# A change to a kernel

A Trainium2 kernel in raw Bass. Each change is traced through the code before it is run; then its result is given, and at the end why.

## The inputs

From the reference program:

~~~python
D_MODEL = 1024
BATCH = 1
SEQ = 1024
DEPTH = 1
HEAD_DIM = 64
N_Q_HEADS = 16
N_KV_HEADS = 4
Q_PER_KV = N_Q_HEADS // N_KV_HEADS
ATTN_WIDTH = N_Q_HEADS * HEAD_DIM
KV_WIDTH = N_KV_HEADS * HEAD_DIM
DILATED_PATTERNS = ((128, 1), (512, 4), (2048, 16))
ATTN_BLOCK = 128
ROPE_THETA = 10000.0
SSM_HEADS = 16
SSM_HEAD_DIM = 64
SSM_WIDTH = SSM_HEADS * SSM_HEAD_DIM
SSM_STATE = 128
SSM_GROUPS = 2
SSM_HEADS_PER_GROUP = SSM_HEADS // SSM_GROUPS
BC_WIDTH = SSM_GROUPS * SSM_STATE
CONV_WIDTH = 4
CONV_CHANNELS = SSM_WIDTH + 2 * BC_WIDTH
SSD_CHUNK = 128
DT_MIN = 0.001
DT_MAX = 0.1
A_INIT_MIN = 1.0
A_INIT_MAX = 16.0
MIX_WIDTH = ATTN_WIDTH + SSM_WIDTH
IN_SPLITS = (
    ATTN_WIDTH,
    ATTN_WIDTH + KV_WIDTH,
    ATTN_WIDTH + 2 * KV_WIDTH,
    ATTN_WIDTH + 2 * KV_WIDTH + CONV_CHANNELS,
    ATTN_WIDTH + 2 * KV_WIDTH + CONV_CHANNELS + SSM_WIDTH,
)
IN_PROJ_COLS = IN_SPLITS[-1] + SSM_HEADS
D_FF = 2816
MACARON_WEIGHT = 0.5
NORM_EPS = 1e-6
~~~

The reference program's inputs, by name, type and shape:

~~~text
x: float32 [1, 1024, 1024]
positions: int32 [1, 1024]
ffn1_pre_norm: float32 [1, 1024]
ffn1_w_gate: float32 [1, 1024, 2816]
ffn1_w_up: float32 [1, 1024, 2816]
ffn1_w_down: float32 [1, 2816, 1024]
ffn1_post_norm: float32 [1, 1024]
mix_pre_norm: float32 [1, 1024]
w_in: float32 [1, 1024, 4112]
conv_w: float32 [1, 4, 1536]
conv_b: float32 [1, 1536]
dt_bias: float32 [1, 16]
a_log: float32 [1, 16]
d_skip: float32 [1, 16]
ssm_norm: float32 [1, 1024]
w_out: float32 [1, 2048, 1024]
mix_post_norm: float32 [1, 1024]
ffn2_pre_norm: float32 [1, 1024]
ffn2_w_gate: float32 [1, 1024, 2816]
ffn2_w_up: float32 [1, 1024, 2816]
ffn2_w_down: float32 [1, 2816, 1024]
ffn2_post_norm: float32 [1, 1024]
~~~

## The kernel

This version passes the check below. Parts that the changes do not touch are left out, as marked.

~~~python
from contextlib import ExitStack
import numpy as np
import concourse.bass as bass
from concourse import mybir
F32 = mybir.dt.float32
FR = mybir.dt.float32r
I32 = mybir.dt.int32
ALU = mybir.AluOpType
ACT = mybir.ActivationFunctionType
P = 128
S = 1024
D = 1024
KT = D // P
KH = KT // 2
# ... lines 15 to 32 left out
NORM_COLS = {"ffn1_pre": 0, "ffn1_post": 8, "mix_pre": 16, "mix_post": 24, "ffn2_pre": 32, "ffn2_post": 40}
# ... lines 34 to 43 left out
FFN_COUNTS = {"gu_in0": 32, "gu_in1": 32, "d_in0": 16 * FG, "d_in1": 16 * FG, "gu_hi": PLAIN, "gu_lo": PLAIN,
              "d_hi": FT, "d_lo": FT, "gu_mm": 2 * PLAIN, "gate": 2 * PLAIN, "up": 2 * PLAIN, "silu": 2 * PLAIN,
              "prod": 2 * PLAIN, "act_hi": 2 * FT, "act_lo": 2 * FT, "down_mm": 16 * FG, "acc": 16 * FG,
              "s_act": 16, "s_dve": 25, "g_in": 16 * SEVEN, "v1_in": 16 * SEVEN + 16, "v2_in": 16 * SEVEN, "t_raw": 4 * SEVEN, "t_hi": 7 * SEVEN,
              "t_lo": 7 * SEVEN, "seven": 7 * SEVEN, "s_out": 3 * SEVEN, "read": 11 * SEVEN}
def build(nc, a):
    with ExitStack() as ctx:
        sems = {}
        def sem(name):
            if name[:3] in ("f1_", "f2_"):
                name = "ff_" + name[3:]
            if name not in sems:
                sems[name] = ctx.enter_context(nc.semaphore(name))
            return sems[name]
# ... lines 58 to 60 left out
        def wait(eng, name, value):
            if not isinstance(value, int) or value > 0:
                eng.wait_ge(sem(name), value + (FFN_COUNTS[name[3:]] if name[:3] == "f2_" else 0))
        nh = at("norm_hi", 0, [P, KT, S], FR)
        nl = at("norm_lo", 32, [P, KT, S], FR)
        acc = at("acc", 64, [P, KT, S])
# ... lines 67 to 75 left out
        sq = at("squares", 180, [P, 2, S])
# ... lines 77 to 80 left out
        g_raw = at("gate_raw", 120, [P, 2, KH, P])
        v_lo = at("up_lo", 124, [P, 2, KH, P], FR)
        v_raw = at("up_raw", 124, [P, 2, KH, P])
        b_hi = at("plain_hi", 128, [P, 3, KH, P], FR)
        t3_hi = at("t3_hi", 134, [P, KH, P], FR)
        t_lo = at("t_lo", 136, [P, 4, KH, P], FR)
        t_raw = at("t_raw", 136, [P, 4, KH, P])
        g2_lo = at("gate_2_lo", 144, [P, KH, P], FR)
        t_hi = at("t_hi", 146, [P, 3, KH, P], FR)
        d3 = at("x_difference", 136, [P, KH, HALF])
        s1_hi = at("s1_hi", 196, [P, KH, HALF], FR)
        s1_lo = at("s1_lo", 206.75, [P, KH, HALF], FR)
        s1_raw = at("s1_raw", 206.75, [P, KH, HALF])
        s2_hi = at("s2_hi", 172, [P, KH, HALF], FR)
        s2_lo = at("s2_lo", 112, [P, KH, HALF], FR)
        s2_raw = at("s2_raw", 112, [P, KH, HALF])
        s4_hi = [at("s4_hi_a", 188, [P, 2, HALF], FR), at("s4_hi_b", 152, [P, 2, HALF], FR)]
        s4_lo = at("s4_lo", 214.75, [P, KH, HALF], FR)
        s4_raw = at("s4_raw", 214.75, [P, KH, HALF])
# ... lines 100 to 184 left out
        def past(t, name):
            per = {"in": 16 * KT // 2, "out": 16 * KT, "a_sq": 2 * KT, "a_sum": 2 * KT, "sum": KT - 1}.get(name, KT)
            return per * (1 if t == "t2" and name in ("hi", "lo", "sq", "sum") else 0)
# ... lines 188 to 192 left out
        class Plan:
            def __init__(self):
                self.steps, self.lines = {}, {}
            def add(self, engine, line, step, cost, *after):
                self.steps[step] = (engine, cost, [x for x in after if x])
                self.lines.setdefault((engine, line), []).append(step)
            def order(self, rank):
                done, free, end, order = dict.fromkeys(self.lines, 0), {}, {}, {}
                while True:
                    best = None
                    for (engine, line), todo in self.lines.items():
# ... lines 204 to 206 left out
                        after = self.steps[step][2]
                        if any(x not in end for x in after):
                            continue
                        ready = max([end[x] + 0.15 for x in after], default=0)
                        key = (round(max(free.get(engine, 0), ready), 3), rank.get((engine, line), 5), ready)
# ... lines 212 to 228 left out
        def rstd_act_rms(act, t, n, bank=6):
            act.wait_ge(sem("rstd_sum_cols"), RSTD[t])
            act.activation(rc0[:], psum[:, bank, 0:CH], ACT.Sqrt, bias=cols[:, EPSC:EPSC + 1], scale=1.0 / n)\
               .then_inc(sem("rstd_rms"), 1)
# ... lines 233 to 235 left out
        def rstd_act(act, t, n):
            rstd_act_rms(act, t, n)
# ... lines 238 to 250 left out
        def post_act(act, t, done, base):
            for h in range(NH2):
                for d in range(KT):
# ... lines 254 to 257 left out
                    act.activation(sqa[:, d % 4, :], acc[:, d, h * HALF:(h + 1) * HALF], ACT.Square)\
                       .then_inc(sem("turn_a_sq"), 1)
        def turn_sp(sp, t, src, dst, after=lambda k: None):
            sp.wait_ge(sem("turn_a_sum"), past(t, "a_sum") + 2 * KT)
            for k in range(KT):
                if k >= 2:
                    sp.wait_ge(sem("turn_x"), past(t, "x") + k - 1)
                    sp.dma_start(dst[k - 2], acc[:, k - 2, :]).then_inc(sem("turn_out"), 16)
                sp.dma_start(xs[:, k % 2, :], src[k]).then_inc(sem(f"turn_in{k % 2}"), 16)
                after(k)
            for k in range(KT - 2, KT):
                sp.wait_ge(sem("turn_x"), past(t, "x") + k + 1)
                sp.dma_start(dst[k], acc[:, k, :]).then_inc(sem("turn_out"), 16)
        scaled = [0]
        def turn_dve(v, t, post, pre, after=lambda k: None):
            def lo(k):
                v.wait_ge(sem("turn_hi"), past(t, "hi") + k + 1)
                v.scalar_tensor_tensor(out=nl[:, k, :], in0=acc[:, k, :], scalar=cols[:, pre + k:pre + k + 1],
                                       in1=nh[:, k, :].bitcast(F32), op0=ALU.mult, op1=ALU.subtract)\
                 .then_inc(sem("turn_lo"), 1)
            for k in range(KT):
                if post is not None:
                    scaled[0] += 1
                    v.wait_ge(sem("rstd_rb"), RSTD[t + "_post"])
                    v.tensor_tensor(acc[:, k, :], acc[:, k, :], rb[:], ALU.mult).then_inc(sem("turn_scaled"), 1)
                    v.wait_ge(sem("turn_scaled"), scaled[0])
                    v.wait_ge(sem(f"turn_in{k % 2}"), past(t, "in") + 16 * (k // 2 + 1))
                    v.scalar_tensor_tensor(out=acc[:, k, :], in0=acc[:, k, :], scalar=post[:, k:k + 1],
                                           in1=xs[:, k % 2, :], op0=ALU.mult, op1=ALU.add).then_inc(sem("turn_x"), 1)
                if pre is not None and k >= 1:
                    lo(k - 1)
                    after(k - 1)
            if pre is not None:
                lo(KT - 1)
                after(KT - 1)
        def add_turn_square(v, k):
            v.wait_ge(sem("turn_sq"), k + 1)
            wait(v, "turn_sum", k - 1)
            v.tensor_tensor(sqs[:], sqs[:], sq[:, k % 2, :], ALU.add).then_inc(sem("turn_sum"), 1)
        def turn_pe_cols(pe, t, k):
            pe.wait_ge(sem("turn_sq"), past(t, "sq") + k + 1)
            tile = sq[:, k % 2, :] if k else sqs[:]
            for c in range(CH):
                mm = pe.matmul(psum[:, 6, c:c + 1], tile[:, c * P:(c + 1) * P], ones[:, 0:1], start=(k == 0 and c == 0),
                               stop=(k == KT - 1 and c == CH - 1), skip_group_check=True)
            if k < KT - 1:
# ... lines 304 to 310 stand in the diff
                else:
# ... lines 312 to 317 stand in the diff
                after(k)
        LAST = FG - 2
        def at_tile(i, s, per, n):
            return per * 2 * i + per * (s - 2) + n
        def half(h):
            return slice(h * HALF, (h + 1) * HALF)
        def pair_of(ap, i, s):
            pairs = ap[s // 2 * 2:ap.shape[0]].rearrange("(r t) p ... -> r t p ...", t=2)
            return tile_of(pairs[:, s % 2], i)
        def g_in_sp(sp, p, tile):
            sp.dma_start(g_raw[:].rearrange("p a k c -> p (a k) c"), tile[:, 0]).then_inc(sem(p + "_g_in"), 16)
        def v_in_sp(sp, p, tile, n):
            sp.dma_start(v_raw[:, n], tile[:, 1, KH * n:KH * n + KH]).then_inc(sem(f"{p}_v{n + 1}_in"), 16)
# ... lines 331 to 335 left out
        def ffn_sp(sp, p, wgu, wd, src):
# ... lines 337 to 364 left out
            sp.dma_start(s1_raw[:], src[0:KH, :, half(0)].rearrange("k p s -> p k s")).then_inc(sem(p + "_v1_in"), 16)
# ... lines 366 to 370 left out
        def product_pe(pe, o, w_hi, w_lo, a_hi, a_lo, more=False):
            for k in range(KH):
                pe.matmul(o, w_hi[:, k, :], a_hi(k), start=(k == 0 and not more), stop=False, skip_group_check=more)
                pe.matmul(o, w_hi[:, k, :], a_lo(k), start=False, stop=False, skip_group_check=more)
                mm = pe.matmul(o, w_lo[:, k, :], a_hi(k), start=False, stop=(k == KH - 1), skip_group_check=more)
            return mm
        def seven_pe(pe, p, i, s, between=lambda: None, sums=False):
            def formed(n):
                if sums:
                    wait(pe, p + "_s_dve", n)
# ... lines 381 to 402 left out
            product_pe(pe, up, b_hi[:, 1], v_lo[:, 1], part(nh, KH, 1), part(nl, KH, 1), True)\
# ... lines 404 to 411 left out
            product_pe(pe, third, t_hi[:, 2], t_lo[:, 2], part(nh, KH, 0), part(nl, KH, 0), True)\
# ... lines 413 to 441 left out
                wait(pe, p + "_acc", 16 * i + u - 3)
                three(0, u % KT, u // KT)
                three(1, u % KT, u // KT).then_inc(sem(p + "_down_mm"), 1)
        def ffn_pe(pe, p, t):
            def pair(bank, slot, m, k, h):
                o, x = banks(bank), slice(h * HALF, (h + 1) * HALF)
                pe.matmul(o, guh[:, slot, m, k, :], nh[:, k, x], start=(k == 0), stop=False)
                pe.matmul(o, guh[:, slot, m, k, :], nl[:, k, x], start=False, stop=False)
# ... lines 450 to 457 stand in the diff
                        mm = pair(2 * h + m, 0, m, k, h)
            mm.then_inc(sem(p + "_gu_mm"), 2)
            if t == "t0":
                pe.wait_ge(sem("consts_in"), 16 * 4)
                rstd_pe_cols(pe, "turn_sum", KT - 1)
            wait(pe, p + "_gu_lo", 2)
            for k in range(KT):
                for m in range(2):
                    mm = pair(4 + m, 1, m, k, 0)
                if k == 2:
                    rstd_pe_rows(pe, t + "_pre", 6)
# ... lines 469 to 475 left out
            for h in range(NH2):
                wait(pe, p + "_act_lo", 3 + h)
                if h == 0:
                    pe.wait_ge(sem("rstd_rb"), RSTD[t + "_pre"])
# ... lines 480 to 498 left out
        def down_dve(v, p, i, first, last=False, t=None, between=lambda h, d: None):
            def square_sum(h, d):
                n = past(t, "a_sum") + h * KT + d
# ... lines 502 to 508 left out
            for h in range(NH2):
                for d in range(KT):
                    between(h, d)
                    u = 16 * i + 8 * h + d
                    a_, b_ = acc[:, d, h * HALF:(h + 1) * HALF], banks(4 + d % 4)
                    wait(v, p + "_down_mm", u + 1)
                    if first:
# ... lines 516 to 523 left out
        START = -1
        def gu_hi(act, p, n):
            wait(act, f"{p}_gu_in{n % 2}", 16 * (n // 2 + 1))
            if n >= 2:
                wait(act, p + "_seven", 7 * SEVEN)
            act.copy(guh[:, n % 2], gul_raw[:, n % 2]).then_inc(sem(p + "_gu_hi"), 1)
        def gu_lo(v, p, n):
            wait(v, p + "_gu_hi", n + 1)
            v.tensor_tensor(gul[:, n % 2], gul_raw[:, n % 2], guh[:, n % 2].bitcast(F32), ALU.subtract)\
             .then_inc(sem(p + "_gu_lo"), 1)
# ... lines 534 to 538 left out
        def d_lo(v, p, i, s):
            wait(v, p + "_d_hi", 2 * i + s + 1)
            v.tensor_tensor(wl[:, s], down_raw(i, s), wh[:, s].bitcast(F32), ALU.subtract).then_inc(sem(p + "_d_lo"), 1)
# ... lines 542 to 545 left out
        def ffn_act(act, p, t, pre):
            def gain(k):
                return cols[:, pre + k:pre + k + 1]
            def both_d_hi():
                for s in range(2):
                    d_hi(act, p, 0, s)
            def plain(u):
                s, h = u // 2, u % 2
                wait(act, p + "_gate", u + 1)
                wait(act, p + "_prod", u)
# ... lines 556 to 570 stand in the diff
            plain(2)
            wait(act, p + "_s_dve", 13)
            wait(act, p + "_gu_mm", 3)
            for k in range(KH):
                act.activation(nh[:, k, half(0)], d3[:, k, :], ACT.Copy, scale=gain(k)).then_inc(sem(p + "_s_act"), 1)
            plain(3)
            if t == "t0":
                act.wait_ge(sem("rope_step"), ROPE_STEPS + 16 * 2)
            for n in range(2):
# ... lines 580 to 648 left out
            for k in range(KH):
                act.activation(nh[:, k, half(0)], s1_raw[:, k, :], ACT.Copy, scale=gain(k)).then_inc(sem(p + "_s_act"), 1)
            gu_hi(act, p, 2)
            gu_hi(act, p, 3)
            for s in range(2):
                d_hi(act, p, TAIL, s)
            yield
        def ffn_dve(v, p, t, pre):
            def gain(k):
                return cols[:, pre + k:pre + k + 1]
            def plain(u, fill=lambda n: None):
                s, h = u // 2, u % 2
                x = half(h)
                b = (0, 2, 4, 0)[u]
                wait(v, p + "_gu_mm", u + 1)
                wait(v, p + "_silu", u)
                v.tensor_tensor(tg[:], banks(b), rb[:, x], ALU.mult).then_inc(sem(p + "_gate"), 1)
                wait(v, p + "_act_lo", u)
                v.tensor_tensor(tu[:], banks(b + 1), rb[:, x], ALU.mult).then_inc(sem(p + "_up"), 1)
                fill(0)
                wait(v, p + "_up", u + 1)
                wait(v, p + "_silu", u + 1)
                v.tensor_tensor(tu[:], ts[:], tu[:], ALU.mult).then_inc(sem(p + "_prod"), 1)
                fill(1)
                wait(v, p + "_act_hi", u + 1)
                v.tensor_tensor(actl[:, s, x], tu[:], acth[:, s, x].bitcast(F32), ALU.subtract).then_inc(sem(p + "_act_lo"), 1)
            def s1_sum(k):
                wait(v, p + "_s_act", k + 1)
# ... lines 677 to 701 stand in the diff
                wait(v, p + "_s_act", 7 + k)
                v.scalar_tensor_tensor(out=nl[:, k, half(0)], in0=d3[:, k, :], scalar=gain(k),
                                       in1=nh[:, k, half(0)].bitcast(F32), op0=ALU.mult, op1=ALU.subtract)\
                 .then_inc(sem(p + "_s_dve"), 1)
            plain(3)
            def s2_low():
                wait(v, p + "_s_act", 6)
                v.tensor_tensor(s2_lo[:], s2_raw[:], s2_hi[:].bitcast(F32), ALU.subtract).then_inc(sem(p + "_s_dve"), 1)
            def s1_low():
                wait(v, p + "_s_act", 5)
                v.tensor_tensor(s1_lo[:], s1_raw[:], s1_hi[:].bitcast(F32), ALU.subtract).then_inc(sem(p + "_s_dve"), 1)
            def s4_low(n):
                wait(v, p + "_s_act", 11 + n)
                v.tensor_tensor(s4_lo[:, 2 * n:2 * n + 2, :], s4_raw[:, 2 * n:2 * n + 2, :], s4_hi[n][:].bitcast(F32),
                                ALU.subtract).then_inc(sem(p + "_s_dve"), 1)
# ... lines 717 to 759 left out
            if t == "t2":
                v.wait_ge(sem("turn_out"), past("t2", "out") + 16 * KT)
            def prepare(h, d):
                {2: lambda: t3_sum(1, 0), 3: lambda: t2_sum(1, 0), 4: lambda: v1_low(1, 0), 5: lambda: t3_low(1, 0),
                 6: lambda: t1_sum(1, 0), 7: lambda: t4_sum(1, 0), 8: lambda: t2_low(1, 0), 9: s2_low, 11: s1_low,
                 13: lambda: t1_low(1, 0), 14: lambda: v2_low(1, 0), 15: lambda: t4_low(1, 0)}.get(h * KT + d, lambda: None)()
            wait(v, p + "_s_dve", 17)
# ... lines 767 to 770 left out
            def tile(i, s, more, between=lambda: None):
# ... lines 772 to 787 left out
                if s:
                    d_lo(v, p, i, 0)
# ... lines 790 to 792 left out
                if s:
                    d_lo(v, p, i, 1)
# ... lines 795 to 835 left out
            def total(i, between=lambda h, d: None):
                for h in range(NH2):
                    for d in range(KT):
                        between(h, d)
                        x = acc[:, d, half(h)]
# ... lines 841 to 844 left out
            def back(h, d):
                if h == 0 and d in (1, 2, 3, 4):
                    k = d - 1
                    wait(v, p + "_s_act", 12 + d)
                    v.scalar_tensor_tensor(out=nl[:, k, half(0)], in0=s1_raw[:, k, :], scalar=gain(k),
                                           in1=nh[:, k, half(0)].bitcast(F32), op0=ALU.mult, op1=ALU.subtract)\
                     .then_inc(sem(p + "_s_dve"), 1)
                elif (h, d) in ((0, 6), (1, 2)):
                    gu_lo(v, p, 2 + h)
# ... lines 854 to 857 left out
                tile(i, 1, True)
            tile(LAST, 0, True, lambda: total(LAST - 1))
            tile(LAST, 1, False)
            total(LAST, back)
            for s in range(2):
                d_lo(v, p, TAIL, s)
            yield
        FFN_ACC = 16 * (FG - 1)
        TAIL = FG - 1
# ... lines 867 to 873 stand in the diff
                for m in range(2):
                    for q in range(2):
                        add("PE", "main", ("gu", v, m, q), 2.72, ("up", v - 2) if v > 1 else None)
                if v % 2:
                    for d in range(4):
                        add("PE", "main", ("down_first", h, d), 0.68, ("act_lo", 2 * h), ("acc", h - 1, 4 + d) if h else None,
                            ("rb", t + "_post0") if h else None)
                    for d in range(4):
                        add("PE", "main", ("down_hi", h, d), 0.45, ("act_hi", 2 * h + 1))
                    for d in range(4):
                        add("PE", "main", ("down_lo", h, d), 0.23, ("act_lo", 2 * h + 1))
                    for d in range(4, KT):
                        add("PE", "main", ("down", h, d), 1.36, ("acc", h, d - 4))
            for v in range(4):
                unit = ("gu", v, 1, 1)
                add("DVE", "gate", ("gate", v), 0.69, unit, ("silu", v - 1) if v else None)
                add("ACT", "silu", ("silu", v), 0.63, ("gate", v), ("prod", v - 1) if v else None)
                add("DVE", "up", ("up", v), 0.69, unit, ("act_lo", v - 1) if v else None)
                add("DVE", "prod", ("prod", v), 0.69, ("silu", v), ("up", v))
                add("ACT", "act_hi", ("act_hi", v), 0.58, ("prod", v))
                add("DVE", "act_lo", ("act_lo", v), 0.69, ("act_hi", v))
            for h in range(2):
                dead = ("gu", 2 * h + 1, 1, 1)
                for d in range(KT):
# ... lines 898 to 904 stand in the diff
                    add("SP", "x_in", ("x_in", t, h, k), 3.0, dead, ("resid", t, 0, k) if h else None)
                    add(*(("POOL", "scale") if (h, k) in POOL_SCALES[t] else ("DVE", "scale")), ("scale", t, h, k),
                        1.31 if (h, k) in POOL_SCALES[t] else 0.69, ("rb", f"{t}_post{h}"))
                    add("DVE", "resid", ("resid", t, h, k), 0.69, ("scale", t, h, k), ("x_in", t, h, k))
                    add("SP", "x_out", ("x_out", t, h, k), 3.0, ("resid", t, h, k))
                    if t == "t3":
                        continue
                    add("ACT", "hi", ("hi", t, h, k), 0.63, ("resid", t, h, k))
                    add("ACT", "sq", ("sq", t, h, k), 0.63, ("resid", t, h, k),
# ... lines 914 to 920 stand in the diff
            add("PE", "rstd", ("cols", e), 1.0, ready)
            add("ACT", "rstd", ("rms", e), 0.3, ("cols", e))
            add("DVE", "rstd", ("rc", e), 0.9, ("rms", e))
            add("PE", "rstd", ("rows", e), 1.0, ("rc", e))
            add("ACT", "rstd", ("rb", e), 0.63, ("rows", e))
        RSTD_RANK = {(x, "rstd"): 0 for x in ("PE", "ACT", "DVE")}
        def tail_plan(t):
            plan = Plan()
            tail_steps(plan.add, t)
            return plan.order(TAIL_RANK)
        def tail_rank():
            rank = dict(RSTD_RANK)
            rank.update({("DVE", x): 1 for x in ("gate", "up", "prod", "act_lo")})
            rank.update({("ACT", x): 1 for x in ("silu", "act_hi")})
            rank.update({("DVE", "acc"): 2, ("DVE", "a_sum"): 2, ("ACT", "a_sq"): 2, ("DVE", "resid"): 3, ("DVE", "scale"): 4})
            rank.update({("PE", "main"): 1, ("PE", "pieces"): 2, ("PE", "v"): 3, ("DVE", "q"): 2, ("DVE", "lo"): 2})
# ... lines 937 to 943 left out
        def half_rms_act(act, e, h, bank):
            act.wait_ge(sem("rstd_sum_cols"), RSTD[e])
            act.activation(rc0[:, 4 * h:4 * h + 4], psum[:, bank, 4 * h:4 * h + 4], ACT.Sqrt, bias=cols[:, EPSC:EPSC + 1],
                           scale=1.0 / D).then_inc(sem("rstd_rms"), 1)
# ... lines 948 to 961 left out
        def rstd_banks(e):
            return RSTD_BANKS.get(e, (7, 6))
        def tail_pe(pe, p, t, step, e):
            i = TAIL
            if step == "gu":
                v, m, q = e
                s, h = v % 2, v // 2
                if m == 0 and q == 0:
                    wait(pe, p + "_gu_lo", 2 + s + 1)
                    if v == 0:
                        wait(pe, p + "_read", 11 * SEVEN)
                        wait(pe, p + "_s_dve", 25)
# ... lines 974 to 1000 left out
            elif step == "cols":
# ... lines 1002 to 1006 left out
                summed = "half_a_sum" if "post" in e[0] else "half_sum"
# ... lines 1008 to 1017 left out
        def scale_half(eng, t, h, k):
            eng.wait_ge(sem("rstd_rb"), RSTD[f"{t}_post{h}"])
            eng.tensor_tensor(acc[:, k, half(h)], acc[:, k, half(h)], rb[:, half(h)], ALU.mult)\
               .then_inc(sem("half_scaled_pool" if (h, k) in POOL_SCALES[t] else "half_scaled"), 1)
        def tail_dve(v, p, t, step, e, post, pre=None):
# ... lines 1023 to 1042 left out
            elif step == "acc":
# ... lines 1044 to 1047 left out
                v.tensor_tensor(acc[:, d, half(h)], banks(4 + d % 4), acc[:, d, half(h)], ALU.add)\
                 .then_inc(sem(p + "_acc"), 1)
            elif step == "a_sum":
# ... lines 1051 to 1055 left out
            elif step == "resid":
                _, h, k = e
                n = past_half(t, h, KT) + k
                every = [(c, a, b) for c in HALF_TURNS for a in range(2) for b in range(KT)]
                every = every[:every.index((t, h, k)) + 1]
                pool = sum((a, b) in POOL_SCALES[c] for c, a, b in every)
                if (h, k) in POOL_SCALES[t]:
                    v.wait_ge(sem("half_scaled_pool"), pool)
                else:
                    v.wait_ge(sem("half_scaled"), len(every) - pool)
# ... lines 1066 to 1071 stand in the diff
                v.scalar_tensor_tensor(out=nl[:, k, half(h)], in0=acc[:, k, half(h)], scalar=pre[:, k:k + 1],
                                       in1=nh[:, k, half(h)].bitcast(F32), op0=ALU.mult, op1=ALU.subtract)\
                 .then_inc(sem("half_lo"), 1)
        def x_square(t, h, k):
            return sqr[:, k % 2, :] if k else sqs[:, half(h)]
        def sum_half(g, t, h, k):
            g.wait_ge(sem("half_sq"), past_half(t, h, KT) + k + 1)
            wait(g, "half_sum", past_half(t, h, KT - 1) + k - 1)
            g.tensor_tensor(sqs[:, half(h)], sqs[:, half(h)], x_square(t, h, k), ALU.add).then_inc(sem("half_sum"), 1)
        def tail_pool(g, step, e):
            if step == "a_sum":
                add_square(g, *e)
            elif step == "scale":
                scale_half(g, *e)
            elif step == "sum":
                sum_half(g, *e)
        def tail_act(act, p, t, step, e, pre=None):
# ... lines 1089 to 1099 left out
            elif step == "a_sq":
# ... lines 1101 to 1103 left out
                act.activation(a_square(t, h, d), acc[:, d, half(h)], ACT.Square).then_inc(sem("half_a_sq"), 1)
# ... lines 1105 to 1108 left out
            elif step == "hi":
                _, h, k = e
                act.wait_ge(sem("half_x"), past_half(t, h, KT) + k + 1)
                act.activation(nh[:, k, half(h)], acc[:, k, half(h)], ACT.Copy, scale=pre[:, k:k + 1])\
                   .then_inc(sem("half_hi"), 1)
            elif step == "sq":
# ... lines 1115 to 1117 left out
                act.activation(x_square(t, h, k), acc[:, k, half(h)], ACT.Square).then_inc(sem("half_sq"), 1)
        def tail_sp(sp, p, t, step, e, src, dst):
# ... lines 1120 to 1125 left out
            else:
                sp.wait_ge(sem("half_x"), past_half(t, h, KT) + k + 1)
                sp.dma_start(dst[k][:, half(h)], acc[:, k, half(h)]).then_inc(sem("half_out"), 16)
        END = tail_plan("t3")
        ROPE_STEPS = 10
        def rope_tables_dve(v):
            n = [0]
            def step(ins):
                n[0] += 1
                ins.then_inc(sem("rope_step"), 1)
                v.wait_ge(sem("rope_step"), n[0])
            step(v.tensor_copy(turns[:], sinq[:].bitcast(I32)))
            step(v.tensor_scalar(ang[:], turns[:], cols[:, INVF:INVF + 1], None, ALU.mult))
            step(v.tensor_scalar(turns[:], ang[:], float(np.float32(1 / TWO_PI)), ROUND, ALU.mult, ALU.add))
            step(v.tensor_scalar(turns[:], turns[:], ROUND, None, ALU.subtract))
# ... lines 1141 to 1147 stand in the diff
            act.wait_ge(sem("rope_step"), 8)
            act.activation(cosq[:], ang[:], ACT.Sin, scale=0.5).then_inc(sem("rope_sin"), 1)
            act.activation(sinq[:], ang[:], ACT.Sin).then_inc(sem("rope_sin"), 1)
        def proj_pe(pe, q, n, slot, bank, gate=None, free=None):
            pe.wait_ge(sem(q + "_w_lo"), n)
            for h in range(NH2):
                if free:
                    free(h)
                x = slice(h * HALF, (h + 1) * HALF)
# ... lines 1157 to 1170 left out
        NT = sum(i + 1 for i in range(CH))
        PARTS = 8
        def cnt(i, j):
            return sum(x + 1 for x in range(i)) + j
# ... lines 1175 to 1179 left out
        TAIL_STEPS = ("gu", "down_first", "down_hi", "down_lo", "down", "cols", "rows", "gate", "up", "prod", "act_lo", "acc",
                      "a_sum", "rc", "scale", "resid", "lo", "silu", "act_hi", "a_sq", "rms", "rb", "hi", "sq", "x_in", "x_out",
                      "sum")
        def first_group_steps(add):
            units, downs = [("gu", v, 1, 1) for v in range(4)], ("down", 1, KT - 1)
            for t in range(2):
                add("ACT", "q", ("q_hi", t), 1.05, units[2])
                add("DVE", "q", ("q_lo", t), 1.22, ("q_hi", t), units[3])
            add("ACT", "weights", ("w_hi", 2), 1.05, downs)
            add("DVE", "weights", ("w_lo", 2), 1.22, ("w_hi", 2))
# ... lines 1190 to 1192 left out
            add("DVE", "v_w", ("v_w_lo",), 2.5, ("v_w_hi",))
            add("SP", "v_in", ("mask_in",), 4.0, ("v_w_lo",))
            add("ACT", "weights", ("w_hi", 3), 1.05, ("w_in", 3))
            add("DVE", "weights", ("w_lo", 3), 1.22, ("w_hi", 3))
            for h in range(NH2):
                for k in range(KT):
                    add("PE", "pieces", ("first", h, k), 2.04 if h else 1.36, ("lo", "t1", h, k), ("q_lo", 1), ("up", 2),
                        ("rb", "t1_pre0") if h else None, ("rb", "t1_post1") if h else None,
                        ("w_lo", 2) if h else None)
                for k in range(0 if h else KT):
                    add("PE", "pieces", ("first_k", k), 0.68, ("lo", "t1", h, k), ("w_lo", 2), ("up", 3))
                for t in range(3):
                    done = ("first", h, KT - 1) if h or t < 2 else ("first_k", KT - 1)
                    add("DVE", "pieces", ("first_scale", t, h), 0.69, done, ("rb", f"t1_pre{h}"),
                        ("first_sin", t, 0) if h else None)
                    add("POOL", "cos", ("first_cos", t, h), 1.33, ("first_scale", t, h))
                for t in range(3):
                    add("PE", "pieces", ("first_rot", t, h), 0.78, ("first_scale", t, h))
                    add("DVE", "pieces", ("first_sin", t, h), 1.4, ("first_rot", t, h), ("first_cos", t, h))
                for c in range(4 * h, 4 * h + 4):
                    add("PE", "v", ("v", c), 3.0, ("v_w_lo",), ("lo", "t1", h, KT - 1), ("acc", 1, 5),
                        ("v_read", c - 2) if c > 1 else None)
                    add("DVE", "v", ("v_read", c), 0.5, ("v", c), ("rc", f"t1_pre{h}"))
        def mixer_plan():
            plan = Plan()
            add = plan.add
            tail_steps(add, "t1")
            first_group_steps(add)
            def weights(w, before):
                add("SP", "weights", ("w_in", w), 4.0, ("w_lo", w - 1))
                add("ACT", "weights", ("w_hi", w), 1.05, ("w_in", w), before)
                add("DVE", "weights", ("w_lo", w), 1.22, ("w_hi", w))
            last = [None] * (len(NEXT_TILES) + STAGED)
            bank, row = ("first_sin", 2, 1), [("first_sin", 2, 1)] * 2
            for f in range(len(last)):
                w = f + 3
                if f:
                    weights(w, last[f - 2] if f > 1 else ("first", 1, KT - 1))
                for h in range(NH2):
# ... lines 1232 to 1235 left out
                    if f < len(NEXT_TILES):
                        g = NEXT_TILES[f][0]
                        add("DVE", "pieces", ("piece", f, h), 0.69, last[f], row[h])
                        add("POOL", "cos", ("cos", f, h), 1.33, ("piece", f, h), ("qk_lo", g - 1, 4))
                    else:
                        add("DVE", "pieces", ("piece", f, h), 0.69, last[f], ("qk_lo", KVH - 1, 4))
                    bank = ("piece", f, h)
                if f < len(NEXT_TILES):
                    for h in range(NH2):
                        add("PE", "fill", ("rot", f, h), 0.78, bank, ("piece", f, h))
                        add("DVE", "pieces", ("sin", f, h), 1.4, ("rot", f, h), ("cos", f, h))
# ... lines 1247 to 1249 left out
            for g in range(KVH):
                add("ACT", "v", ("v_hi", g), 0.6, ("values", g - 1, CH - 1, CH - 1) if g else ("v_read", CH - 1),
                    None if g else ("x_out", "t1", 1, KT - 1))
                add("DVE", "v", ("v_lo", g), 0.69, ("v_hi", g))
                for n in range(5):
                    add("ACT", "qk", ("qk_hi", g, n), 1.05, ("sin", 3 * g - 1, 1) if g else ("first_sin", 2, 1),
                        ("score", g - 1, CH - 1, 3) if g else ("x_out", "t1", 1, KT - 1))
                    add("DVE", "qk", ("qk_lo", g, n), 1.22, ("qk_hi", g, n))
            for n, (g, i, hh) in enumerate(SCORES):
# ... lines 1259 to 1262 left out
                add("DVE", "max", ("max", g, i, hh), 0.14 + 0.125 * w, ("score", g, i, hh), ("mask_in",), ("v", CH - 1))
                add("ACT", "exp", ("exp", g, i, hh), 0.27 + 0.105 * w, ("max", g, i, hh))
                add("DVE", "recip", ("recip", g, i, hh), 0.17, ("exp", g, i, hh))
                add("POOL", "norm", ("norm", g, i, hh), 0.34 + 0.086 * w, ("recip", g, i, hh))
            for n, (g, i, j) in enumerate(BLOCKS):
# ... lines 1268 to 1271 left out
                add("DVE", "low", ("low", g, i, j), 0.69, ("high", g, i, j))
                add("PE", "values", ("values", g, i, j), 0.46, ("low", g, i, j), ("v_lo", g),
                    ("end", *UNITS[u - 1]) if u else None)
            for u, (g, i) in enumerate(UNITS):
                add("ACT", "end", ("end_lo", g, i), 0.6, ("values", g, i, i), ("end", *UNITS[u - 1]) if u else None)
                add("DVE", "end", ("end", g, i), 0.8, ("end_lo", g, i), ("att_out", g - 1) if g and i == 0 else None)
# ... lines 1278 to 1280 left out
            rank |= {("PE", "score"): 1, ("PE", "turn"): 2, ("PE", "values"): 3, ("PE", "fill"): 9, ("DVE", "pieces"): 1,
                    ("DVE", "weights"): 8, ("ACT", "weights"): 8}
# ... lines 1283 to 1321 left out
        def first_pe(pe, step, e):
            i = TAIL
            if step == "first":
# ... lines 1325 to 1327 left out
                pe.wait_ge(sem("half_lo"), past_half("t1", h, KT) + k + 1)
# ... lines 1329 to 1340 left out
            elif step == "first_k":
# ... lines 1342 to 1345 left out
                pe.wait_ge(sem("half_lo"), past_half("t1", 0, KT) + k + 1)
# ... lines 1347 to 1414 left out
        def v_pe(pe, c):
# ... lines 1416 to 1418 left out
            if c % 4 == 0:
                pe.wait_ge(sem("half_lo"), past_half("t1", c // 4, KT) + KT)
# ... lines 1421 to 1429 left out
        def att_pe(pe):
# ... lines 1431 to 1464 left out
            for step, *e in MIXER["PE"]:
                if step in TAIL_STEPS:
                    tail_pe(pe, "f1", "t1", step, e)
                elif step in ("first", "first_k", "first_rot", "v"):
# ... lines 1469 to 1492 left out
        def qk_hi(act, g, n):
            if n == 0:
                act.wait_ge(sem("at_sum"), 6 * g + 6)
                if g == 0:
                    act.wait_ge(sem("half_out"), 16 * past_half("t3", 0, KT))
# ... lines 1498 to 1510 left out
        def att_act(act):
# ... lines 1512 to 1522 left out
            for step, *e in MIXER["ACT"]:
                if step in TAIL_STEPS:
                    tail_act(act, "f1", "t1", step, e, cols[:, 16:24])
# ... lines 1526 to 1535 left out
                elif step == "v_hi":
                    if e[0] == 0:
                        act.wait_ge(sem("v_read"), 2 * CH)
                        act.wait_ge(sem("half_out"), 16 * past_half("t3", 0, KT))
# ... lines 1540 to 1575 left out
        def att_dve(v):
# ... lines 1577 to 1597 left out
            for step, *e in MIXER["DVE"]:
                if step in TAIL_STEPS:
                    tail_dve(v, "f1", "t1", step, e, hcols[:, 8:16], cols[:, 16:24])
# ... lines 1601 to 1636 left out
        def att_pool(gp):
# ... lines 1638 to 1642 left out
            for step, *e in MIXER["POOL"]:
                if step in TAIL_STEPS:
                    tail_pool(gp, step, e)
# ... lines 1646 to 2007 left out
        def out_act(act):
# ... lines 2009 to 2021 left out
            rstd_act_rms(act, "gt0", 512, 2)
# ... lines 2023 to 2026 left out
            rstd_act_rms(act, "gt1", 512, 2)
# ... lines 2028 to 2035 left out
        def out_dve(v):
# ... lines 2037 to 2048 left out
            for i in range(OUT_PAIRS):
                def between(h, d):
# ... lines 2051 to 2054 left out
                    if i + 1 < OUT_PAIRS:
                        step = {(0, 2): (out_w_lo, 0), (0, 6): (out_a_lo, 0), (1, 2): (out_w_lo, 1),
                                (1, 5): (out_a_lo, 1)}.get((h, d))
# ... lines 2058 to 2065 left out
                down_dve(v, "wo", i, i == 0, i == OUT_PAIRS - 1, "t2", between)
# ... lines 2067 to 2076 left out
            for t in range(8):
                s = t % 2
                g.wait_ge(sem("gt_skip"), t + 1)
                g.wait_ge(sem(f"gt_z_in{s}"), 16 * (t // 2 + 1))
                g.tensor_tensor(yt[:, t, :], yt[:, t, :], zr[:, s, :], ALU.mult).then_inc(sem("gt_z"), 1)
                if t:
                    total(t - 1)
            total(7)
        WO_ACC = 16 * (OUT_PAIRS - 1)
# ... lines 2086 to 2093 stand in the diff
            for n, t in enumerate((ident, tri, ones, rot)):
                sp.dma_start(t[:], a["squares"][n]).then_inc(sem("consts_in"), 16)
            sp.dma_start(gul_raw[:, 1], a["gu1"][1]).then_inc(sem("f1_gu_in1"), 16)
            for n in range(2):
                sp.dma_start(wl_raw[:, n], a["d1"][n]).then_inc(sem(f"f1_d_in{n}"), 16)
            sp.wait_ge(sem("rope_step"), ROPE_STEPS)
            for n, t in enumerate((cosq, sinq)):
                sp.dma_start(rope[n].rearrange("q f t -> (q f) t"), t[:]).then_inc(sem("rope_step"), 16)
            seven_first_sp(sp, "f1", a["gu1"])
            ffn_sp(sp, "f1", a["gu1"], a["d1"], a["x"])
            sp.wait_ge(sem("rope_step"), ROPE_STEPS + 16 * 2)
# ... lines 2105 to 2112 left out
            for step, *e in MIXER["SP"]:
                if step in TAIL_STEPS:
                    tail_sp(sp, "f1", "t1", step, e, a["x"], x1)
# ... lines 2116 to 2132 left out
            def xz_weights(first, end):
                with sp.Fori(first, end) as n:
# ... lines 2135 to 2173 left out
            sp.wait_ge(sem("half_out"), 16 * past_half("t3", 0, KT))
            turn_sp(sp, "t2", x1, x2)
            seven_first_sp(sp, "f2", a["gu2"])
            sp.wait_ge(sem("turn_out"), past("t2", "out") + 16 * KT)
            ffn_sp(sp, "f2", a["gu2"], a["d2"], x2)
            for step, *e in END["SP"]:
                tail_sp(sp, "f2", "t3", step, e, x2, a["out"])
            sp.wait_ge(sem("half_out"), 16 * 2 * KT * len(HALF_TURNS))
        @block.tensor
        def _(pe):
            ffn_pe(pe, "f1", "t0")
# ... lines 2185 to 2187 left out
            out_pe(pe)
            rstd_pe_cols(pe, "turn_a_sum", past("t2", "a_sum") + 2 * KT)
            rstd_pe_rows(pe, "t2_post")
            ffn_pe(pe, "f2", "t2")
            for step, *e in END["PE"]:
                tail_pe(pe, "f2", "t3", step, e)
        @block.scalar
        def _(act):
            act.wait_ge(sem("cols_in"), 16 * 2)
# ... lines 2197 to 2207 stand in the diff
            ssd_act(act)
            out_act(act)
            post_act(act, "t2", "wo_acc", WO_ACC)
            f = ffn_act(act, "f2", "t2", NORM_COLS["ffn2_pre"])
            step = next(f)
            rstd_act_rms(act, "t2_post", D)
            step(START)
            rstd_act_rows(act, "t2_post")
            turn_act(act, "t2", True, NORM_COLS["ffn2_pre"], step)
            next(f)
            for step, *e in END["ACT"]:
                tail_act(act, "f2", "t3", step, e)
        @block.vector
        def _(v):
            v.wait_ge(sem("cols_in"), 16 * 2)
            v.tensor_scalar(hcols[:], cols[:, 0:48], 0.5, None, ALU.mult).then_inc(sem("half_cols"), 1)
            v.wait_ge(sem("half_cols"), 1)
# ... lines 2225 to 2234 stand in the diff
            next(f)
            att_dve(v)
            xz_dve(v)
            ssd_dve(v)
            out_dve(v)
            f = ffn_dve(v, "f2", "t2", NORM_COLS["ffn2_pre"])
            step = next(f)
            rstd_dve(v, "t2_post")
            step(START)
            turn_dve(v, "t2", cols[:, 24:32], NORM_COLS["ffn2_pre"], step)
            next(f)
            for step, *e in END["DVE"]:
                tail_dve(v, "f2", "t3", step, e, hcols[:, 40:48])
        @block.gpsimd
        def _(g):
# ... lines 2250 to 2257 stand in the diff
    tri = (r[:, None] <= r[None, :]) * 1.0
    rot = np.zeros((P, P))
    for b in (0, HD):
        for i in range(HD // 2):
            rot[b + HD // 2 + i, b + i] = -1.0
            rot[b + i, b + HD // 2 + i] = 1.0
    squares = np.stack([ident, tri, np.ones((P, P)), rot]).astype(np.float32)
    dist = r[:, None] + (S - P) - np.arange(S)[None, :]
    times = sum((((dist >= 0) & (dist % dil == 0) & (dist <= (win // dil) * dil)) * 1) for win, dil in ((128, 1), (512, 4), (2048, 16)))
# ... lines 2267 to 2269 left out
def kernel(**inputs):
# ... lines 2271 to 2318 left out
    return np.ascontiguousarray(y.reshape(D, S).T).reshape(x["x"].shape)
~~~

## The check

Each version is built for the chip and then run in the instruction-level simulator with its race detector on. The run must end, and the outputs must be finite and agree with the reference within bounds. A version can fail by a data race, a semaphore race, a deadlock, NaN or inf, wrong values, a read of memory that it has not written, or a refusal by the build. The simulator fills memory that was never written with NaN and refuses most reads of bytes that still belong to an earlier tile.

## Change 1, to the kernel above

~~~diff
--- before.py
+++ after.py
@@ -304,7 +304,7 @@
                 mm.then_inc(sem("turn_sum"), 1)
             else:
                 mm.then_inc(sem("rstd_sum_cols"), 1)
-        def turn_act(act, t, post, pre, after=lambda k: None):
+        def turn_act(act, t, post, pre, after=lambda k: None, first=lambda: None):
             for k in range(KT):
                 if post is not None:
                     act.wait_ge(sem("turn_x"), past(t, "x") + k + 1)
@@ -312,6 +312,8 @@
                     act.wait_ge(sem(f"x_in{k}"), 16)
                 act.activation(nh[:, k, :], acc[:, k, :], ACT.Copy, scale=cols[:, pre + k:pre + k + 1])\
                    .then_inc(sem("turn_hi"), 1)
+                if k == 0:
+                    first()
                 if k >= 3:
                     act.wait_ge(sem("turn_sum"), past(t, "sum") + (k - 2 if t == "t0" else k - 1))
                 act.activation(sq[:, k % 2, :] if k else sqs[:], acc[:, k, :], ACT.Square).then_inc(sem("turn_sq"), 1)
@@ -450,8 +452,10 @@
                 return pe.matmul(o, gul[:, slot, m, k, :], nh[:, k, x], start=False, stop=(k == KT - 1))
             wait(pe, p + "_gu_lo", 1)
             for k in range(KT):
-                if t == "t2":
-                    turn_pe_cols(pe, t, k)
+                if t == "t2" and k:
+                    turn_pe_cols(pe, t, k - 1)
+                    if k == KT - 1:
+                        turn_pe_cols(pe, t, k)
                 pe.wait_ge(sem("turn_lo"), past(t, "lo") + k + 1)
                 for h in range(NH2):
                     for m in range(2):
@@ -556,15 +560,22 @@
                 act.activation(ts[:], tg[:], ACT.Silu).then_inc(sem(p + "_silu"), 1)
                 wait(act, p + "_prod", u + 1)
                 act.copy(acth[:, s, half(h)], tu[:]).then_inc(sem(p + "_act_hi"), 1)
-            yield lambda k: {START: lambda: gu_hi(act, p, 0), 6: lambda: gu_hi(act, p, 1), 7: lambda: both_d_hi()}.get(k, lambda: None)()
-            rstd_act_rms(act, t + "_pre", D)
-            for k in range(KH):
+            def s1_part(k):
                 act.activation(s1_raw[:, k, :], acc[:, KH + k, half(0)], ACT.Copy, scale=gain(KH + k))\
                    .then_inc(sem(p + "_s_act"), 1)
+            def after(k):
+                if k >= KH:
+                    s1_part(k - KH)
+                if k == KT - 2:
+                    gu_hi(act, p, 1)
+                elif k == KT - 1:
+                    both_d_hi()
+            yield lambda k: gu_hi(act, p, 0) if k == START else after(k)
+            rstd_act_rms(act, t + "_pre", D)
             rstd_act_rows(act, t + "_pre", 6)
             plain(0)
             plain(1)
-            wait(act, p + "_s_dve", 4)
+            wait(act, p + "_s_dve", 7)
             act.copy(s1_hi[:], s1_raw[:]).then_inc(sem(p + "_s_act"), 1)
             wait(act, p + "_s_dve", 8)
             act.copy(s2_hi[:], s2_raw[:]).then_inc(sem(p + "_s_act"), 1)
@@ -677,25 +688,30 @@
                 v.scalar_tensor_tensor(out=s1_raw[:, k, :], in0=acc[:, k, half(0)], scalar=gain(k), in1=s1_raw[:, k, :],
                                        op0=ALU.mult, op1=ALU.add).then_inc(sem(p + "_s_dve"), 1)
             def s2_sum(k):
-                wait(v, p + "_s_dve", k + 1)
+                wait(v, p + "_s_dve", 2 * k + 1)
                 v.scalar_tensor_tensor(out=s2_raw[:, k, :], in0=acc[:, k, half(1)], scalar=gain(k), in1=s1_raw[:, k, :],
                                        op0=ALU.mult, op1=ALU.subtract).then_inc(sem(p + "_s_dve"), 1)
             def s4_sum(k):
-                wait(v, p + "_s_dve", KH + k + 1)
+                wait(v, p + "_s_dve", 2 * k + 2)
                 v.scalar_tensor_tensor(out=s4_raw[:, k, :], in0=acc[:, KH + k, half(1)], scalar=gain(KH + k),
                                        in1=s2_raw[:, k, :], op0=ALU.mult, op1=ALU.add).then_inc(sem(p + "_s_dve"), 1)
-            yield lambda k: {START: lambda: gu_lo(v, p, 0), 6: lambda: gu_lo(v, p, 1)}.get(k, lambda: None)()
+            def after(k):
+                if t == "t2" and k >= KH:
+                    s1_sum(k - KH)
+                    s2_sum(k - KH)
+                if k == KT - 2:
+                    gu_lo(v, p, 1)
+            yield lambda k: gu_lo(v, p, 0) if k == START else after(k)
+            if t == "t0":
+                for k in range(KH):
+                    s1_sum(k)
+                    s2_sum(k)
+            d_lo(v, p, 0, 0)
             rstd_dve(v, t + "_pre")
-            d_lo(v, p, 0, 0)
+            d_lo(v, p, 0, 1)
             v.wait_ge(sem("rstd_rb"), RSTD[t + "_pre"])
-            plain(0, s1_sum)
-            plain(1, lambda n: s1_sum(2 + n))
-            for k in range(KH):
-                s2_sum(k)
-            d_lo(v, p, 0, 1)
-            plain(2, s4_sum)
-            for k in range(2, KH):
-                s4_sum(k)
+            plain(0, s4_sum)
+            plain(1, lambda n: s4_sum(2 + n))
             wait(v, p + "_gu_mm", 2)
             v.tensor_tensor(d3[:], acc[:, 0:KH, half(0)], acc[:, 0:KH, half(1)], ALU.subtract).then_inc(sem(p + "_s_dve"), 1)
             for k in range(KH):
@@ -867,7 +883,7 @@
         HALF_TURNS = ("t1", "t3")
         def past_half(t, h, per):
             return per * (2 * HALF_TURNS.index(t) + h)
-        POOL_SCALES = {"t1": (), "t3": ((1, 1), (1, 3), (1, 5), (1, 7))}
+        POOL_SCALES = {"t1": (), "t3": ()}
         def tail_steps(add, t):
             for v in range(4):
                 s, h = v % 2, v // 2
@@ -898,7 +914,7 @@
                     add("DVE", "acc", ("acc", h, d), 0.69, ("down_lo" if d < 4 else "down", h, d))
                     add("ACT", "a_sq", ("a_sq", t, h, d), 0.63, ("acc", h, d), dead)
                     if d:
-                        add(*(("DVE", "a_sum") if h else ("POOL", "a_sum")), ("a_sum", t, h, d), 0.69 if h else 1.31,
+                        add("DVE", "a_sum", ("a_sum", t, h, d), 0.69,
                             ("a_sq", t, h, d), ("a_sum", t, h, d - 1) if d > 1 else ("a_sq", t, h, 0))
                 rstd_steps(add, f"{t}_post{h}", ("a_sum", t, h, KT - 1))
                 for k in range(KT):
@@ -914,7 +930,7 @@
                         ("sum", t, h, k - 2) if k > 2 else ("sum", t, 0, KT - 1) if h else None)
                     add("DVE", "lo", ("lo", t, h, k), 0.69, ("hi", t, h, k))
                     if k:
-                        add("POOL", "sum", ("sum", t, h, k), 1.31, ("sq", t, h, k), ("sq", t, h, 0))
+                        add("DVE", "sum", ("sum", t, h, k), 0.69, ("sq", t, h, k), ("sq", t, h, 0))
                 if t != "t3":
                     rstd_steps(add, f"{t}_pre{h}", ("sum", t, h, KT - 1))
         def rstd_steps(add, e, ready):
@@ -1066,6 +1082,8 @@
                 v.wait_ge(sem(f"x_in{k}"), 16 * (2 * HALF_TURNS.index(t) + h + 2))
                 v.scalar_tensor_tensor(out=acc[:, k, half(h)], in0=acc[:, k, half(h)], scalar=post[:, k:k + 1],
                                        in1=res[:, k, half(h)], op0=ALU.mult, op1=ALU.add).then_inc(sem("half_x"), 1)
+            elif step == "sum":
+                sum_half(v, *e)
             elif step == "lo":
                 _, h, k = e
                 v.wait_ge(sem("half_hi"), past_half(t, h, KT) + k + 1)
@@ -1141,7 +1159,13 @@
             for c in (C1, C2, C3):
                 step(v.scalar_tensor_tensor(out=ang[:], in0=turns[:], scalar=-c, in1=ang[:], op0=ALU.mult, op1=ALU.add))
             step(v.tensor_scalar(ang[:], ang[:], PI_IN, -PI_IN, ALU.min, ALU.max))
+        def rope_cos_dve(v):
             v.wait_ge(sem("rope_sin"), 2)
+            n = [8]
+            def step(ins):
+                n[0] += 1
+                ins.then_inc(sem("rope_step"), 1)
+                v.wait_ge(sem("rope_step"), n[0])
             step(v.tensor_tensor(cosq[:], cosq[:], cosq[:], ALU.mult))
             step(v.tensor_scalar(cosq[:], cosq[:], -2.0, 1.0, ALU.mult, ALU.add))
         def rope_tables_act(act):
@@ -2086,8 +2110,8 @@
         @block.sync
         def _(sp):
             sp.dma_start(cols[:], a["cols"]).then_inc(sem("cols_in"), 16)
+            sp.dma_start(acc[:, 0, :], a["x"][0]).then_inc(sem("x_in0"), 16)
             sp.dma_start(sinq[:].bitcast(I32), a["pos"]).then_inc(sem("cols_in"), 16)
-            sp.dma_start(acc[:, 0, :], a["x"][0]).then_inc(sem("x_in0"), 16)
             sp.dma_start(gul_raw[:, 0], a["gu1"][0]).then_inc(sem("f1_gu_in0"), 16)
             for k in range(1, KT):
                 sp.dma_start(acc[:, k, :], a["x"][k]).then_inc(sem(f"x_in{k}"), 16)
@@ -2197,11 +2221,10 @@
             f = ffn_act(act, "f1", "t0", NORM_COLS["ffn1_pre"])
             step = next(f)
             def after(k):
-                if k == 0:
+                if k == 2:
                     rope_tables_act(act)
-                    step(START)
                 step(k)
-            turn_act(act, "t0", None, NORM_COLS["ffn1_pre"], after)
+            turn_act(act, "t0", None, NORM_COLS["ffn1_pre"], after, lambda: step(START))
             next(f)
             att_act(act)
             xz_act(act)
@@ -2225,10 +2248,13 @@
             rope_tables_dve(v)
             f = ffn_dve(v, "f1", "t0", NORM_COLS["ffn1_pre"])
             step = next(f)
-            step(START)
             def after(k):
                 if k:
                     add_turn_square(v, k)
+                else:
+                    step(START)
+                if k == 4:
+                    rope_cos_dve(v)
                 step(k)
             turn_dve(v, "t0", None, NORM_COLS["ffn1_pre"], after)
             v.wait_ge(sem("consts_in"), 16 * 4)
@@ -2250,8 +2276,6 @@
             att_pool(g)
             ssd_pool(g)
             gate_pool(g)
-            for step, *e in END["POOL"]:
-                tail_pool(g, step, e)
 def shape_constants():
     r = np.arange(P)
     ident = np.eye(P)
~~~

### Trace

1. Hunks in order.
 - `turn_act` gains `first`, called at k = 0 between the `nh` write and the Square.
 - `ffn_pe` runs `turn_pe_cols` one iteration late for t2 (bank 6, `turn_sum`).
 - `ffn_act` moves four `s1_raw` copies into `after(4..7)`; the `s1_hi` wait goes from 4 to 7.
 - `ffn_dve` interleaves s1/s2 sums, moves s4 sums into `plain(0)`/`plain(1)`, and moves both `d_lo`.
 - `POOL_SCALES["t3"]` is emptied; `a_sum` and `sum` go to DVE; `tail_dve` gains `sum`.
 - The rope cosine steps are split off to DVE `after(4)`; the Sin activations move to ACT k = 2.
 - SP loads x[0] before pos; START moves in t0; the END Pool loop is removed.

2. Does `s_dve` still mean what each waiter expects? New order: s1(0)=1, s2(0)=2, s1(1)=3, s2(1)=4, s1(2)=5, s2(2)=6, s1(3)=7, s2(3)=8, s4(0..3)=9..12, d3=13. `s2_sum(k)` waits 2k+1: 1, 3, 7 for k = 0, 1, 3, each being s1(k). `s4_sum(k)` waits 2k+2: 2, 4, 8, each being s2(k). ACT's `s1_hi` waits 7, so s1(3) is in; `s2_hi` waits 8. The later `wait(act, p + "_s_dve", 13)` still names d3. The total remains 25, so the f2 offset holds.

3. `s_act`: s1_part(0..3) gives 1..4, and `s1_sum(k)` waits k+1. The next increments, `s1_hi`=5 and `s2_hi`=6, match `s1_low` and `s2_low`. In t2, `s1_sum` reads `acc[:, k]` written by DVE itself. DVE's automatic DRAIN after each op does not make such a read safe, but ACT incremented `s_act` only after waiting `turn_x` for block KH+k, so the write had completed. `s4_sum` reads `acc[:, KH+k, half(1)]` by the same chain.

4. Can the late `turn_pe_cols` deadlock t2? PE iteration 1 runs cols(0), iteration 2 cols(1), iteration 7 cols(6) and cols(7). ACT at k = 3 waits `turn_sum` past+2, meaning cols(1), which PE issues in iteration 2 before waiting `turn_lo` 3. PE reaches that iteration once lo(1) is done, which needs only hi(1). At k = 7 ACT waits past+6, cols(5), in iteration 6 after lo(5); DVE supplies lo(5) at its k = 6, needing hi(5). cols(7) needs Square 7, which needs only cols(5). No cycle. Slot k%2 is rewritten only after cols(k-2) was read; `sqs` has no other writer inside the turn.

5. New waits inside the turn. DVE `after(4)` in t2 waits `s_act` 1, from ACT `after(4)`; ACT k = 4 needs `turn_sum` past+3, cols(2), which is PE iteration 3 and needs lo(2). Already issued. DVE `after(6)` waits `gu_hi` 2; ACT k = 6 needs cols(4), in iteration 5 after lo(4). Available. For t0, ACT k = 6 needs `turn_sum` 4, the add of square 4, made in DVE `after(4)`. That closes too.

6. Rope in t0. `rope_tables_dve` makes 1+1+1+1+3+1 = 8 steps, so ACT's `rope_step` 8 is met before the turn. `rope_cos_dve` starts `n = [8]`, waits `rope_sin` 2 (ACT k = 2, which needs no turn sum), then reaches 9 and 10. SP's wait for `ROPE_STEPS` = 10 follows the DMAs that the turn needs. Each step retains its own wait.

7. Do `ang`, `cosq` and `sinq` survive longer? Between step 8 and Sin, ACT now also writes `nh` blocks 1-2, `sq` and `guh` slot 0, and DVE writes `nl` and `gul` slot 0. The addresses of the rope tiles are in left-out lines. `cosq`/`sinq` were already live until SP's DMA finished, through the whole turn, and ACT's `rope_step` 42 wait guards later reuse. `ang` remains open, not shown faulty.

8. Earlier `s1_raw`, `s2_raw`, `s4_raw` writes. They occupy 206.75-214.75, 112-120 and 214.75-222.75 KiB. None meets the printed `sq` (180-188), `acc` (64-96) or `nh`/`nl` (0-64). `xs` in t2 has a hidden address; that is the main unseen overlap. `d3` at 136 retains `gu_mm` 2, and `g_raw` is not involved.

9. `d_lo(0,0)` now precedes `rstd_dve`. It waits `d_hi` 1, which ACT gives in `after(7)`, ahead of `rstd_act_rms`. PE's rows need DVE, which needs nothing from PE beyond the column sums. The `d_lo` count order 1, 2 is kept. The s4 sums fill `plain(0)` and `plain(1)` without PE data.

10. START in t0: ACT's `first()` gives `gu_hi` 1 at k = 0; DVE waits for it after lo(0), whose hi(0) came before. PE waits `gu_lo` 1. In t2, `first` defaults to nothing and START is called explicitly as before.

11. Tail. With empty sets, `pool` = 0 and `resid` waits `half_scaled` for `len(every)`, all DVE increments. `add_square` takes an engine; DVE already ran it for h = 1. `sum_half(v, ...)` is SBUF with SBUF, legal on DVE, waiting its own `half_sum` k-1 beyond the past. "sum" is in `TAIL_STEPS`, so MIXER DVE dispatches it. With `a_sum` on DVE and `POOL_SCALES["t3"]` empty, END has no Pool line and removing the loop leaves nothing unrun.

12. Could the new DVE order deadlock against ACT's `a_sq` waits (hidden)? `acc` and `a_sum` both have rank 2 and ties go by `ready`, so an old sum precedes the acc four blocks later. `sq` carries its dependence on `sum` k-2 in the plan. The order of rstd events t1_pre0 and t1_post1 could move: by the costs, pre0 is ready roughly 35 µs after `dead` and post1 near 44 µs, so it likely stays.

13. SP order: ACT and DVE wait `cols_in` for both DMAs (32), so putting x[0] between them changes no count. `x_in0` has its own semaphore.

14. No fault follows from the printed lines. The riskiest new access is `s1_raw`/`s2_raw` during the t2 turn; its data order is closed by `wait(v, p + "_s_act", k + 1)` and `wait(v, p + "_s_dve", 2 * k + 1)`, while overlap with `xs` or with `ang` in t0 stays unseen and would show as a data race. The forecast is a pass.

Verdict before the run: it passes the check (chance of passing: 75 in 100).

### Result

The version deadlocked.

~~~text
DeadlockException: Deadlock detected!
simulate(): machine quiescent with 9 timeline(s) still parked — deadlock:
  Core 0: DVE waits for ACT, ACT waits for DVE.
  The program has branches, so an instruction said to be still to come may never run.
  Core 0: DVE is stuck at I-10704 (TensorScalarPtr, kernel.py:719): ff_s_act (Sem216) is 6 and must be >= 7. ACT I-8440 (Activation, kernel.py:586) would add 1, but comes 4 instructions after I-8434, where ACT is stuck; 25 more instructions would add to it.
  Core 0: ACT is stuck at I-8434 (EventSemaphore, just before kernel.py:560): ff_gate (Sem219) is 2 and must be >= 3. DVE I-10713 (TensorTensor, kernel.py:676) would add 1, but comes 5 instructions after I-10704, where DVE is stuck; 11 more instructions would add to it.
  Core 0: SP is stuck at I-206 (DMACopy, kernel.py:330): ff_t_lo (Sem119) is 0 and must be >= 7. DVE I-10737 (TensorTensor, kernel.py:754) would add 1, but comes 19 instructions after I-10704, where DVE is stuck; 83 more instructions would add to it.
  Core 0: PL is stuck at I-15051 (EventSemaphore, just before kernel.py:1430): pj_read (Sem180) is 0 and must be >= 1. DVE I-11645 (TensorScalarPtr, kernel.py:1399) would add 1, but comes 512 instructions after I-10704, where DVE is stuck; 47 more instructions would add to it.
  Core 0: PE is stuck at I-1006 (EventSemaphore, just before ker
~~~

## Trying a fix

DVE waits for `ff_s_act` 7 with the count at 6; ACT waits for `ff_gate` 3 with the count at 2. The six `s_act` increments are four `s1_part`, `s1_hi` and `s2_hi`; the seventh follows `plain(2)` in `ffn_act`. That call needs the third gate from DVE. The change deleted `plain(2, s4_sum)` from `ffn_dve` while moving the s4 sums into `plain(0)` and `plain(1)`, so DVE goes from two gates and `d3` straight to the `7 + k` waits, and the next gate is in `plain(3)`, behind them. A repair must supply DVE's unit 2 without repeating any s4 sum. Its old place, ahead of `d3`, fits: ACT asks for `s_dve` 13 only after its own `plain(2)`. The PE entry is cut off.

~~~diff
--- before.py
+++ after.py
@@ -713,4 +713,5 @@
             plain(0, s4_sum)
             plain(1, lambda n: s4_sum(2 + n))
+            plain(2)
             wait(v, p + "_gu_mm", 2)
             v.tensor_tensor(d3[:], acc[:, 0:KH, half(0)], acc[:, 0:KH, half(1)], ALU.subtract).then_inc(sem(p + "_s_dve"), 1)
~~~

DVE's unit 2 now gives gate 3, `up`, `prod` and `act_lo` in step with ACT's `plain(2)`, and the default `fill` leaves `s_dve` at 12 before `d3`. The per-unit totals again match `FFN_COUNTS`, on which f2 relies. What remains is what the deadlock hid: overlaps of the early sums with left-out tiles in the t2 turn, and the new DVE order in the tail plan. These keep the forecast below certainty. Chance of passing: 72 in 100.

The patched version passed the check.

The pass confirms that the missing unit 2 on DVE was the whole fault that the check could find; the patched version was not run on a chip. The patch cures it and gives up no part of the change: the s4 sums stay early. By the printed waits, `plain(2)` between the `d3` subtraction and the loop would also break the cycle, since `d3` itself waits only for `gu_mm` 2. That the totals match `FFN_COUNTS` rests on the value of `PLAIN`, which stands on a left-out line; the pass agrees with it. No run tested the other hunks alone.

## Why change 1 failed

The rule is in the code: the in-order streams of both engines must contain each paired step, in compatible order. Before the change, ACT and DVE each called `plain(0)` to `plain(3)` in that order. The cycle holds on every schedule, so a chip would hang as well (not run); the Trainium skill's page on debugging hangs names unsatisfiable semaphore waits as such a cause.

The trace in hindsight. Step 9 stopped short. It said, rightly as far as it goes, "The s4 sums fill `plain(0)` and `plain(1)` without PE data" and followed only the fill functions, not the call `plain(2, s4_sum)` that the diff removes. Step 1 had already recorded that hunk as moving sums, with no line for the lost call.

Step 2 stopped too early as well. It checked that `wait(act, p + "_s_dve", 13)` names d3 but not whether ACT reaches that line, which stands directly behind ACT's `plain(2)`. Step 3 counted `s_act` to 6 and did not go on to the DVE wait for 7. Step 14's "No fault follows from the printed lines" is therefore false, and so is its forecast of a pass.

Listing the `plain` calls in the printed code would have shown it: 0, 1, 2, 3 on ACT and 0, 1, 3 on DVE. The recounted sums in step 2 and the `turn_sum` values in steps 4 and 5 hold, and the patched version keeps them.

To carry over. When a change touches a call to a paired step, as here where work passed to it as an argument was moved, list the step's calls on both engines before and after. A removed call takes its semaphore increments with it, so check every wait that still counts on them: which increment now meets it, and whether the engine that makes it can get there. The next wait alone is not enough: here DVE's next wait after the edit, for `gu_mm` 2, is met, and the one behind it is not.
